# A change to a kernel

A Trainium2 kernel in raw Bass. Each change is traced through the code before it is run; then its result is given, and at the end why.

## The inputs

From the reference program:

~~~python
D_MODEL = 1024
BATCH = 1
SEQ = 2048
DEPTH = 1
D_MIX = D_MODEL
D_LRU = D_MIX // 2
D_HY = D_MIX - D_LRU
LRU_HEADS = 8
LRU_HEAD_DIM = D_LRU // LRU_HEADS
LRU_CONV = 4
LRU_C = 8.0
HY_ORDER = 2
HY_CONV = 3
HY_BANDS = 16
HY_EMB = 2 * HY_BANDS + 1
HY_FFN = 64
HY_FAST_DECAY_PCT = 0.3
HY_SLOW_DECAY_PCT = 1.5
HY_DECAY_TARGET = 1e-2
D_IN = 2 * D_LRU + (HY_ORDER + 1) * D_HY
N_GROUPS = 4
EXPERTS_PER_GROUP = 8
N_EXPERTS = N_GROUPS * EXPERTS_PER_GROUP
TOP_K = 2
D_EXPERT = D_MODEL // 2
MOE_BLOCK = 128
EPS = 1e-6
kernel_name = "hybrid_lru_hyena_hmoe_encoder"
~~~

The reference program's inputs, by name, type and shape:

~~~text
x: float32 [1, 2048, 1024]
norm_mix_g: float32 [1, 1024]
w_in: float32 [1, 1024, 2560]
lru_conv_w: float32 [1, 4, 512]
lru_conv_b: float32 [1, 512]
lru_wr_f: float32 [1, 8, 64, 64]
lru_br_f: float32 [1, 512]
lru_wi_f: float32 [1, 8, 64, 64]
lru_bi_f: float32 [1, 512]
lru_lambda_f: float32 [1, 512]
lru_wr_b: float32 [1, 8, 64, 64]
lru_br_b: float32 [1, 512]
lru_wi_b: float32 [1, 8, 64, 64]
lru_bi_b: float32 [1, 512]
lru_lambda_b: float32 [1, 512]
hy_conv_w: float32 [1, 3, 1536]
hy_conv_b: float32 [1, 1536]
hy_filt_w1: float32 [1, 33, 64]
hy_filt_b1: float32 [1, 64]
hy_filt_freq1: float32 [1, 64]
hy_filt_w2: float32 [1, 64, 64]
hy_filt_b2: float32 [1, 64]
hy_filt_freq2: float32 [1, 64]
hy_filt_w3: float32 [1, 64, 2048]
hy_skip: float32 [1, 2, 512]
grp_norm_lru_g: float32 [1, 512]
grp_norm_hy_g: float32 [1, 512]
w_out: float32 [1, 1024, 1024]
norm_ffn_g: float32 [1, 1024]
router_group_w: float32 [1, 1024, 4]
router_group_b: float32 [1, 4]
router_expert_w: float32 [1, 1024, 32]
router_expert_b: float32 [1, 32]
exp_w1: float32 [1, 32, 1024, 512]
exp_w3: float32 [1, 32, 1024, 512]
exp_w2: float32 [1, 32, 512, 1024]
norm_final_g: float32 [1024]
~~~

## The kernel

This version passes the check below. Parts that the changes do not touch are left out, as marked.

~~~python
import math
from contextlib import ExitStack
import numpy as np
import concourse.bass as bass
from concourse import mybir
from concourse.bass import ds
P = 128
SEQ, D = 2048, 1024
CH = 512
KC = D // P
CT = CH // P
NCHUNK = SEQ // 512
# ... lines 13 to 17 left out
PAIRS = N2 // 2
NT = 16
N_GROUPS, PER_GROUP = 4, 8
N_EXP = N_GROUPS * PER_GROUP
D_EXP = 512
N_BLOCKS = SEQ * 2 // P + N_EXP
# ... lines 24 to 31 left out
    def __init__(self, eng, sem, base=0):
        self.eng, self.sem, self.base, self.n = eng, sem, base, 0
# ... lines 34 to 37 left out
BASE = 16
class PhaseSemaphores:
    def __init__(self, nc, ctx, suffix=""):
        self.nc, self.ctx, self.suffix, self.from_base, self.from_zero = nc, ctx, suffix, [], []
# ... lines 42 to 55 left out
def in_place(nc, ctx, name, shape):
    offset = -(-nc.sbuf_base // 32) * 32
    low = ctx.enter_context(nc.sbuf_tensor(f"{name}_lo", shape, F32R))
    return low, nc.alloc_sbuf_tensor_at(f"{name}_raw", shape, F32, offset=offset)
def norm_and_filters(nc, dram, h_hi, h_lo, X, invn, ident, kst_out, marks):
# ... lines 61 to 65 left out
    with ExitStack() as ctx:
        sb = lambda name, shape, dt=F32: ctx.enter_context(nc.sbuf_tensor(name, shape, dt))
        sem = PhaseSemaphores(nc, ctx)
# ... lines 69 to 84 left out
        gain = sb("gain", [P, D])
# ... lines 86 to 95 left out
        ka, acc, kt0 = [kst[:, 3], split(ka1)], split(acc_flat), split(gain)
        skip = [dec[R * o:R * o + 1, 0, o, :] for o in range(2)]
        pair = lambda name: ctx.enter_context(nc.psum_tensor(name, [P, 2, CH], F32))
        pk, pa = [pair("fk0"), pair("fk1")], [pair("fp0"), pair("fp1")]
        flat = [pk[n // 2][:, n % 2, :] for n in range(4)]
        junk = pa[1].rearrange("p a n -> p (a n)")
# ... lines 102 to 108 left out
        def _(sp):
# ... lines 110 to 120 left out
            for h in range(2):
                src = dram["hy_filt_w3"].rearrange("o i (d r c) -> (o i) d r c", d=2, r=2)[:, h]
                sp.dma_start(w3[R * h:R * h + R, :, :], src).then_inc(f_in, 16)
# ... lines 124 to 146 left out
        def _(pool):
# ... lines 148 to 151 left out
            pool.memset(acc, 0.0).then_inc(summed, 1)
            for j in range(N2):
                pool.wait_ge(abs_ready, j + 1)
                pool.wait_ge(summed, j + 2)
                pool.tensor_tensor(acc, acc, ka[j % 2], ALU.add).then_inc(summed, 1)
        @block.tensor
        def _(pe):
# ... lines 159 to 209 left out
            for o in range(2):
                for c in range(CT):
                    place = (o * CT + c) * 2
# ... lines 213 to 216 left out
        def _(act):
            for g in range(GROUPS):
                act.dma_start(X[:, g * per:(g + 1) * per, :], x_t[:, g * per:(g + 1) * per, :]).then_inc(x_in[g], 16)
            def square(first, last):
                for i in range(first, last):
# ... lines 222 to 225 left out
                    act.activation(junk, X[:, i, :], ACT.Square, accum_out=ssq[:, i:i + 1]).then_inc(squares, 1)
# ... lines 227 to 230 left out
            def turned(first, last):
                for i in range(first, last):
                    act.wait_ge(tp_ready, i + 1)
                    act.activation(X[:, i, :], pa[i % 2].rearrange("p a n -> p (a n)"), ACT.Copy).then_inc(evacuated, 1)
# ... lines 235 to 251 left out
            def evacuate(i):
# ... lines 253 to 255 left out
                act.activation(kst[:, i % 3], pa[i % 2][:, :, :], ACT.Copy).then_inc(kst_ready, 1)
# ... lines 257 to 259 left out
            for j in range(2, N2):
                magnitude(j)
                evacuate(j - 2)
                if j % 2 == 0 or j == N2 - 1:
                    i = min(j // 2 - 1, NT - 1) if j < N2 - 1 else NT - 1
                    act.activation(h_hi[:, i, :], X[:, i, :], ACT.Copy).then_inc(high, 1)
# ... lines 266 to 268 left out
        def _(dve):
# ... lines 270 to 293 left out
            def low_part(i):
                dve.wait_ge(high, i + 1)
                dve.tensor_tensor(h_lo[:, i, :], X[:, i, :], h_hi[:, i, :].bitcast(F32), ALU.subtract).then_inc(low, 1)
# ... lines 297 to 333 left out
def project_and_lru(nc, dram, h_hi, h_lo, invn, ident, ps, kst_out, marks):
    with ExitStack() as ctx:
        sb = lambda name, shape, dt=F32: ctx.enter_context(nc.sbuf_tensor(name, shape, dt))
        sem = PhaseSemaphores(nc, ctx)
# ... lines 338 to 351 left out
        w_lo, w_raw = in_place(nc, ctx, "wp", [P, 2, KC, P])
# ... lines 353 to 358 left out
        I, Q = [spread_out.rearrange("p b l g n -> p (b l g n)"), hc[:, 1, :]], tst.rearrange("p t n -> p (t n)")
# ... lines 360 to 371 left out
        place, gate_place, n_fill = {}, {}, 0
# ... lines 373 to 378 left out
        after = lambda f, n=3: 4 * f + n + 1
# ... lines 380 to 384 left out
        def at_least(eng, s, count):
            if count > 0:
                eng.wait_ge(s, count)
        marks.update(weighed=weighed, xraw=xraw, WG=WG, fs=fs, mm_done=mm_done, evac=evac, tr_evac=tr_evac, xc_ready=xc_ready, sa_out=sa_out,
                     gates_done=after(gate_place[CT - 1] + 3), projected=after(place["g", CT - 1]),
                     last_chunk=lambda n: after(place["g", CT - 1], n))
        block = yield
        @block.sync
        def _(sp):
            def load_w(j):
                name, c = TILES[j]
                sp.dma_start(w_raw[:, j % 2], w_v[:, :, COLUMN[name] + c * P:COLUMN[name] + c * P + P]).then_inc(w_in[j % 2], 16)
            def load_gates(c):
                for g, name in enumerate(gates):
                    for h in range(2):
                        src = dram[name].rearrange("o h i j -> (o h) i j")[c * 2 + h]
                        sp.dma_start(WG[R * h:R * h + R, g, R * h:R * h + R], src).then_inc(wg_in, 16)
# ... lines 402 to 414 left out
            for j, t in enumerate(TILES):
                if j == len(TILES) - 1:
                    marks["early_loads"](sp)
                sp.wait_ge(mm_done, after(place[t]))
# ... lines 419 to 435 left out
        def _(pool):
# ... lines 437 to 449 left out
        def _(pe):
            def project(j):
                f, s = place[TILES[j]], j % 2
                pe.wait_ge(w_low, j + 1)
                for n in range(NCHUNK):
                    at_least(pe, evac, after(f - 1, n))
                    out = pj[n].rearrange("p (t q) -> p t q", q=P)
                    for k in range(KC):
                        cols = slice(k * P, k * P + P)
                        hi, lo = h_hi[:, 4 * n:4 * n + 4, cols], h_lo[:, 4 * n:4 * n + 4, cols]
# ... lines 460 to 519 left out
        def _(act):
            col = lambda q, c: PT[:, q, c:c + 1]
            col_of = lambda q, c, d: (PT_swapped if c and d else PT)[:, q, c:c + 1]
            def high(j):
                at_least(act, w_in[j % 2], 16 * (j // 2))
                act.activation(w_hi[:, j % 2], raw_tile(j), ACT.Copy).then_inc(w_high, 1)
# ... lines 526 to 541 left out
            def evacuate_turned(s):
                if s % 3 != 1:
                    at_least(act, tst_out, 16 * (s // 3 * 2 + (s % 3) // 2))
                for b in range(4):
                    act.wait_ge(tr_done, group(s) + b + 1)
                    act.activation(tst[:, 4 * b:4 * b + 4, :], tp[b].rearrange("p (t n) -> p t n", n=P), ACT.Copy).then_inc(tr_evac, 1)
            def evacuate_spread(c, b):
                first = c * PER_C + SPREAD
                at_least(act, sa_out[b % 2], 32 * c + 16 * (b // 2))
                for g in range(2):
                    act.wait_ge(tr_done, first + 2 * b + g + 1)
                    act.activation(spread_out[:, b % 2, :, g, :], tp[2 * b % 4 + g].rearrange("p (t n) -> p t n", n=P), ACT.Copy).then_inc(tr_evac, 1)
# ... lines 554 to 631 left out
        def _(dve):
            step = Steps(dve, steps)
            col = lambda q, c: PT[:, q, c:c + 1]
            def low(j):
                dve.wait_ge(w_high, j + 1)
                dve.tensor_tensor(w_lo[:, j % 2], raw_tile(j), w_hi[:, j % 2].bitcast(F32), ALU.subtract).then_inc(w_low, 1)
# ... lines 638 to 646 left out
            def hyena_conv(s):
                dve.wait_ge(evac, after(place[HY[s]]))
# ... lines 649 to 652 left out
            def lru_conv(c):
                dve.wait_ge(evac, after(place["x", c]))
# ... lines 655 to 676 left out
            def gate_result(c):
                by_row = lambda a: a.rearrange("p (n q) -> p n q", n=HALF)
                for n in range(NCHUNK):
                    rows = slice(n * HALF // NCHUNK, (n + 1) * HALF // NCHUNK)
                    dve.wait_ge(evac, after(place["g", c], n))
# ... lines 682 to 743 left out
def conv(nc, dram, h_at, ps, kst_out, marks):
    with ExitStack() as ctx:
        sb = lambda name, shape, dt=F32: ctx.enter_context(nc.sbuf_tensor(name, shape, dt))
        sem = PhaseSemaphores(nc, ctx)
# ... lines 748 to 757 left out
        K = 1024
        at = lambda name, shape, offset, dt=F32: nc.alloc_sbuf_tensor_at(name, shape, dt, offset=offset)
# ... lines 760 to 763 left out
        w_raw = at("wo_raw", [P, KC, D], marks["w_at"] + 32 * K)
# ... lines 765 to 803 left out
        def _(sp):
# ... lines 805 to 813 left out
            def load_wo(b):
                sp.dma_start(w_raw[:, 2 * b:2 * b + 2, :], dram["w_out"].rearrange("o (k p) n -> p (o k) n", p=P)[:, 2 * b:2 * b + 2, :]).then_inc(wo_in[b], 16)
# ... lines 816 to 858 left out
        def _(pe):
# ... lines 860 to 936 left out
        def _(act):
            def signal(n):
                for r in range(2):
# ... lines 940 to 942 left out
                    act.activation(zs[:, n % 2, r, :], pz[:, r, :], ACT.Copy).then_inc(zs_ready, 1)
            def result(n):
# ... lines 945 to 947 left out
                act.activation(qo[:, n % 2], pq[:, :, :], ACT.Copy).then_inc(q_evac, 1)
            def high(k):
                if k % 2 == 0:
                    act.wait_ge(wo_in[k // 2], 16)
                act.activation(w_hi[:, k, :], w_raw[:, k, :], ACT.Copy, scale=gAB[:, k // 4, k % 4:k % 4 + 1]).then_inc(w_high, 1)
# ... lines 953 to 962 left out
            for l in range(NT):
# ... lines 964 to 967 left out
                act.activation(spread_out[:, c % 3, l % 2 * 2, :], (pz, *pk)[l % 3][:, 0, :], ACT.Copy).then_inc(a_act, 1)
            blocks(1)
        @block.gpsimd
        def _(pool):
# ... lines 972 to 982 left out
        def _(dve):
            def products(n):
                dve.wait_ge(k_mm, n + 1)
                for r, out in ((0, by_r), (1, by_i)):
                    dve.wait_ge(zs_ready, 2 * n + r + 1)
                    if n >= 2:
                        dve.wait_ge(yr_ready, n - 1)
                        dve.wait_ge(yi_ready, n - 1)
                    dve.tensor_tensor(out[:, n % 2], pk[n % 2][:, :, :], zs[:, n % 2, r, :].unsqueeze(1).broadcast_to([P, 2, CH]), ALU.mult).then_inc(prod, 1)
                dve.wait_ge(prod, 2 * n + 2)
                if n >= 2:
                    dve.wait_ge(inv_mm, n - 1)
                both = dve.tensor_tensor(yi[:, n % 2, :], by_r[:, n % 2, 1, :], by_i[:, n % 2, 0, :], ALU.add)
                if n % PAIRS == 0:
                    both.then_inc(y0_i, 1)
                    dve.wait_ge(y0_i, n // PAIRS + 1)
                    both = dve.tensor_copy(yi[0:1, n % 2, :], by_i[0:1, n % 2, 1, :])
                both.then_inc(yi_ready, 1)
            def low(k):
                dve.wait_ge(w_high, k + 1)
                dve.scalar_tensor_tensor(out=w_lo[:, k, :], in0=w_raw[:, k, :], scalar=gAB[:, k // 4, k % 4:k % 4 + 1], in1=w_hi[:, k, :].bitcast(F32),
                                         op0=ALU.mult, op1=ALU.subtract).then_inc(w_low, 1)
# ... lines 1005 to 1038 left out
    B, Inv = np.zeros((HALF, 2, N2, 2, N2)), np.zeros((HALF, 2, N2, 2, N2))
# ... lines 1040 to 1072 left out
def output_projection(nc, dram, ident, marks):
    NL = N_GROUPS + N_EXP
    with ExitStack() as ctx:
        sb = lambda name, shape, dt=F32: ctx.enter_context(nc.sbuf_tensor(name, shape, dt))
        sem = PhaseSemaphores(nc, ctx)
# ... lines 1078 to 1096 left out
        gain = sb("gain_ffn", [P, D])
# ... lines 1098 to 1104 left out
        junk = sb("junk5", [P, D])
        st = sb("st5", [P, 2, 12])
        bank = lambda name: ctx.enter_context(nc.psum_tensor(name, [P, 512], F32))
# ... lines 1108 to 1115 left out
        def at_least(eng, s, count):
            if count > 0:
                eng.wait_ge(s, count)
        @block.sync
        def _(sp):
            load = lambda dst, src: sp.dma_start(dst, src).then_inc(par_in, 16)
# ... lines 1122 to 1127 left out
            def load_y(t):
                at_least(sp, ya_split, t - 3)
                sp.dma_start(yt[:, t % 4], dram["YT"][t].rearrange("p k n -> p (k n)")).then_inc(y_in[t % 4], 16)
# ... lines 1131 to 1167 left out
        def _(pool):
            def order_quarters(t):
                pool.wait_ge(h_ready, t + 1)
                at_least(pool, h_out, 16 * t)
                pool.tensor_copy(h_quarters[:, :, :, :], h[:, t % 2, :].rearrange("p (q a k) -> p q k a", q=4, k=KC)).then_inc(quartered, 1)
# ... lines 1173 to 1185 left out
        def _(pe):
# ... lines 1187 to 1266 left out
        def _(act):
            def first_half(t):
# ... lines 1269 to 1273 left out
                act.activation(y_hi[:, s, 0, :], yt[:, t % 4, :], ACT.Copy).then_inc(ya_round, 1)
            def second_half(t):
# ... lines 1276 to 1280 left out
                act.activation(junk[:, 0:CH], z[:, s, :], ACT.Square, accum_out=st[:, s, 8:9]).then_inc(z_squared, 1)
                act.wait_ge(z_turned, t + 1)
                act.activation(y_hi[:, s, 1, :], pz[:, :], ACT.Copy).then_inc(zb_round, 1)
            def turned(t):
                for b in range(2):
                    act.wait_ge(tr, 2 * t + b + 1)
                    at_least(act, lg_mm, t // 2)
                    act.activation(hT[:, 4 * b:4 * b + 4, t % 2, :], by_k(pt[b]), ACT.Copy).then_inc(hT_ready, 1)
                act.wait_ge(quartered, t + 1)
                act.dma_start(dram["H2"][t * P:t * P + P, :], h_quarters.rearrange("p q k a -> p (q k a)")).then_inc(h_out, 16)
            def copy_logits(n):
                act.wait_ge(lg_mm, n + 1 + n // (NT // 2 - 1))
                at_least(act, folded, n)
                act.activation(lgS[:, :], lgT, ACT.Copy).then_inc(lg_copied, 1)
            first_half(0)
            second_half(0)
            for t in range(NT):
                s, q = t % 2, t % 4
                act.wait_ge(ms_inv, t + 1)
                act.activation(st[:, s, 4:6], st[:, s, 2:4], ACT.Sqrt).then_inc(rms_ready, 1)
# ... lines 1301 to 1311 left out
                act.activation(junk[:, :], X2[:, q, :], ACT.Square, accum_out=st[:, s, 9:10]).then_inc(s2_ready, 1)
                act.wait_ge(ms2_inv, t + 1)
                act.activation(st[:, s, 7:8], st[:, s, 6:7], ACT.Sqrt).then_inc(rs2, 1)
# ... lines 1315 to 1320 left out
        def _(dve):
# ... lines 1322 to 1331 left out
            def split_a(t):
# ... lines 1333 to 1335 left out
                dve.tensor_tensor(y_lo[:, s, 0, :], yt[:, t % 4, :], y_hi[:, s, 0, :].bitcast(F32), ALU.subtract).then_inc(ya_split, 1)
            def split_b(t):
                s = t % 2
                dve.wait_ge(zb_round, t + 1)
                dve.tensor_tensor(y_lo[:, s, 1, :], pz[:, :], y_hi[:, s, 1, :].bitcast(F32), ALU.subtract).then_inc(zb_split, 1)
# ... lines 1341 to 1343 left out
            for t in range(NT):
# ... lines 1345 to 1349 left out
                dve.tensor_scalar(st[:, s, 0:1], psq[:, 0:1], 1.0 / CH, EPS, ALU.mult, ALU.add).then_inc(ms, 1)
                dve.wait_ge(ms, t + 1)
                dve.reciprocal(st[:, s, 2:4], st[:, s, 0:2]).then_inc(ms_inv, 1)
# ... lines 1353 to 1356 left out
                for c in range(2):
                    cols = slice(c * 512, (c + 1) * 512)
# ... lines 1359 to 1369 left out
                for c in range(2):
                    cols = slice(c * 512, (c + 1) * 512)
# ... lines 1372 to 1377 left out
                dve.tensor_scalar(st[:, s, 10:11], st[:, s, 9:10], 1.0 / D, EPS, ALU.mult, ALU.add).then_inc(ms2, 1)
                dve.wait_ge(ms2, t + 1)
                dve.reciprocal(st[:, s, 6:7], st[:, s, 10:11]).then_inc(ms2_inv, 1)
# ... lines 1381 to 1385 left out
                dve.scalar_tensor_tensor(out=h[:, s, :], in0=X2[:, q, :], scalar=st[:, s, 7:8],
                                         in1=gain[:, :], op0=ALU.mult, op1=ALU.mult).then_inc(h_ready, 1)
            add_bias(NT // 2 - 1)
        yield
def route(nc, marks):
    NL = N_GROUPS + N_EXP
    FAR = 99.0
    with ExitStack() as ctx:
        sem = PhaseSemaphores(nc, ctx)
# ... lines 1395 to 1397 left out
        idx_set, weight_set = sem("idx_set"), sem("weight_set")
        token_ready, picked, tables_ready, pick_ready = sem("token_ready"), sem("picked"), sem("tables_ready"), sem("pick_ready")
        marks.update(idx_set=idx_set, weight_mm=weight_mm, weight_set=weight_set)
        LG, weight, idx, spot, nblk, tables = yield sem
# ... lines 1402 to 1410 left out
        sb = lambda name, shape, dt=F32: put("xg", name, shape, dt)
        blank, token, pick = sb("blank", [P, IDX_COLS]), sb("token", [P, IDX_COLS], F16), sb("pick", [P, 4, 4, P // 4], F16)
        place_i, place = sb("place_i", [P, 2, 2, NT], I32), sb("place", [P, 2, 2, NT])
# ... lines 1414 to 1431 left out
        def _(pool):
# ... lines 1433 to 1437 left out
        def _(pe):
# ... lines 1439 to 1462 left out
        def _(act):
            act.activation(tri16[:, :], tri[:, :], ACT.Copy).then_inc(tables_ready, 1)
            act.activation(ones16[:, :], ones[:, :], ACT.Copy).then_inc(tables_ready, 1)
# ... lines 1466 to 1469 left out
            for c in range(2):
                act.wait_ge(hit, BASE + 2 * c + 2)
                act.activation(row[:, c, :, :], row16[:, c, :, :], ACT.Copy).then_inc(row_ready, 1)
        @block.vector
        def _(dve):
# ... lines 1475 to 1477 left out
            def first_max(x, m, c, onehot, n):
                place = pos8[:, 0:n].unsqueeze(1).broadcast_to([P, NT, n])
                step(dve.tensor_reduce(m[:, :], x, AX.X, ALU.max))
                tt(c, x, over_last(m[:, :], n), ALU.is_equal)
                tt(c, c, place, ALU.mult)
                step(dve.tensor_reduce(one1[:, :], c, AX.X, ALU.min))
                tt(onehot, place, over_last(one1[:, :], n), ALU.is_equal)
# ... lines 1485 to 1487 left out
            dve.tensor_tensor(e4[:, :, :], lg, over_last(m4[:, :], 4), ALU.subtract).then_inc(e_ready, 1)
# ... lines 1489 to 1493 left out
            dve.tensor_tensor(ex[:, :], m2[:, :], m1[:, :], ALU.subtract).then_inc(e_ready, 1)
            for i, o in enumerate((o1, o2)):
# ... lines 1496 to 1506 left out
            step(dve.tensor_tensor_scan(base[:, 1:], pt[:, 0:NT * N_EXP - 1], again[:, 1:], 0.0, ALU.add, ALU.mult))
# ... lines 1508 to 1510 left out
            tt(over[:, :, :], over_last(total[:, :], NT - 1), thr[:, :].unsqueeze(1).broadcast_to([P, N_EXP, NT - 1]), ALU.is_gt)
# ... lines 1512 to 1515 left out
            step(dve.tensor_copy(nblk[:, 0, :], nb[:, :]))
            step(dve.tensor_copy(nblk[:, 1, :], cum[:, :]))
            tt(cum[:, :], cum[:, :], nb[:, :], ALU.subtract)
            step(dve.tensor_scalar(cum[:, :], cum[:, :], float(P), float(LEAD * P), ALU.mult, ALU.add))
            tt(pos[:, :, :], by_t(pp), by_t(base), ALU.add)
            tt(pos[:, :, :], pos[:, :, :], cum[:, :].unsqueeze(1).broadcast_to([P, NT, N_EXP]), ALU.add)
# ... lines 1522 to 1527 left out
            step(dve.tensor_copy(place[:, :, :, :], place_i[:, :, :, :]))
            across = lambda a, n: a.unsqueeze(1).broadcast_to([P, NT, n])
            for c in range(2):
                dve.tensor_tensor(hit16[:, c, :, :], across(line[:, 0:IDX_COLS], IDX_COLS), over_last(place[:, 0, c, :], IDX_COLS), ALU.is_equal).then_inc(hit, 1)
                dve.tensor_tensor(row16[:, c, :, :], across(line[:, :], P), over_last(place[:, 1, c, :], P), ALU.is_equal).then_inc(hit, 1)
# ... lines 1533 to 1535 left out
            step(dve.tensor_tensor(g_lo[:, :, :], gates[:, :, :], g_hi[:, :, :].bitcast(F32), ALU.subtract))
# ... lines 1537 to 1542 left out
            dve.tensor_scalar(token[:, :], pr[:, 0:IDX_COLS], 1.0, 1.0, ALU.max, ALU.subtract).then_inc(token_ready, 1)
            step(dve.tensor_scalar(blank[:, :], pr[:, 0:IDX_COLS], 0.0, pad[:, 0:1], ALU.is_equal, ALU.mult))
            dve.scalar_tensor_tensor(out=spot[:, :], in0=pr[:, 0:IDX_COLS], scalar=-1.0, in1=blank[:, :], op0=ALU.add, op1=ALU.add).then_inc(idx_set, 1)
            dve.wait_ge(picked, BASE + 1)
            dve.tensor_scalar(idx.rearrange("p j n -> p (j n)"), pq[:, 0:4 * IDX_COLS], quarter[:, 0:1], None, ALU.add).then_inc(idx_set, 1)
# ... lines 1548 to 1552 left out
                dve.tensor_tensor(weight[:, :], weight[:, :], pw[:, IDX_COLS:2 * IDX_COLS], ALU.add).then_inc(weight_set, 1)
            marks["set_weight"] = set_weight
        yield
def experts(nc, dram, ident, marks):
    with ExitStack() as ctx:
        sb = lambda name, shape, dt=F32: ctx.enter_context(nc.sbuf_tensor(name, shape, dt))
        sem = PhaseSemaphores(nc, ctx)
        FT = D_EXP // P
        SLABS = KC + FT
        PAIRS, H_PAIRS = SLABS // 2, KC // 2
        raw_in = [sem(f"raw_in{r}") for r in range(PAIRS)]
        pool_passed, act_passed = sem("pool_passed"), sem("act_passed")
        xg_in, y_out, all_added = sem("xg_in", 0), sem("ye_out", 0), sem("all_added", 0)
        marks["all_added"] = all_added
        rounded, lowered, lowered_last, used = sem("w_rnd"), sem("w_low"), sem("w_low_last"), sem("w_used")
        D_PAIRS = PAIRS - 1
        spot_ready, y_added = sem("spot_ready"), sem("y_added")
        idx_ready, trx, xhi_ready, xlo_ready = sem("idx_ready"), sem("trx"), sem("xhi_ready"), sem("xlo_ready")
# ... lines 1571 to 1589 stand in the diff
        bank = lambda name: ctx.enter_context(nc.psum_tensor(name, [P, 512], F32))
        p1, p3, pta = bank("p1"), bank("p3"), bank("pta")
        py = [bank("pyy0"), bank("pyy1")]
# ... lines 1593 to 1608 stand in the diff
                    blocks_of(e2 * 2 + r, r)
                    if following:
                        following(e2 * 2 + r + 1, eng.snap(B), 1 - r)
            if following:
                blocks_of(N_EXP - 2, 0)
                following(N_EXP - 1, eng.snap(B), 1)
                blocks_of(N_EXP - 1, 1)
            return eng.snap(B)
        def clear_results(dve):
            dve.memset(py[0][:, :], 0.0)
            dve.memset(py[1][:, :], 0.0).then_inc(y_done, 1)
        marks["clear_results"] = clear_results
# ... lines 1621 to 1641 stand in the diff
                for j in range(4):
                    pool.indirect_dma_start(out=xg[:, j, :], out_offset=None, in_=quarter_rows,
                                            in_offset=bass.IndirectOffsetOnAxis(ap=idx[:, j, LEAD:LEAD + 1], axis=0)).then_inc(xg_in, 16)
            def gather(B):
                pool.tensor_copy(cur[:, :], idx[:, :, ds(B + LEAD, 1)].rearrange("p j a -> p (j a)")).then_inc(idx_ready, 1)
                pool.wait_ge(idx_ready, BASE + B)
                pool.sem_inc(pool_passed, 1)
                for j in range(4):
                    pool.indirect_dma_start(out=xg[:, j, :], out_offset=None, in_=quarter_rows,
                                            in_offset=bass.IndirectOffsetOnAxis(ap=cur[:, j:j + 1], axis=0)).then_inc(xg_in, 16)
            def gather_after(B):
                pool.wait_ge(trx, BASE + B + 1)
                pool.wait_ge(xg_in, B * 64 + 64)
                gather(B + 1)
            def scatter(B):
                pool.wait_ge(y_evac, BASE + B + 1)
                pool.tensor_copy(cur_spot[:, :], spot[:, ds(B, 1)]).then_inc(spot_ready, 1)
                pool.wait_ge(spot_ready, BASE + B + 1)
                pool.sem_inc(pool_passed, 1)
                pool.indirect_dma_start(out=rows, out_offset=bass.IndirectOffsetOnAxis(ap=cur_spot[:, :], axis=0),
# ... lines 1662 to 1669 stand in the diff
            rows = dram["X2"].rearrange("t p d -> (t p) d")
            quarter_rows = dram["H2"].rearrange("t (q d) -> (t q) d", q=4)
            pool.wait_ge(marks["idx_set"], BASE + 2)
            gather_first()
            gather_after(0)
            split_last(0, 0, 0)
            def body(e, B):
                scatter(B)
                gather_after(B + 1)
                added(B)
            B = per_block(pool, "pool", body, split_last)
# ... lines 1681 to 1684 left out
            pool.wait_ge(xg_in, B * 64 + 128)
            pool.sem_inc(pool_passed, 1)
        @block.tensor
        def _(pe):
# ... lines 1689 to 1691 left out
            def products(acc, hi, lo, k, whi, wlo, n):
                for i, (x, w) in enumerate(((hi, whi), (hi, wlo), (lo, whi))):
                    mm = pe.matmul(acc[:, :], x[:, k, :], w, start=(k == 0 and i == 0), stop=(k == n - 1 and i == 2))
                return mm
            def transpose_a():
                for k in range(FT):
                    last = pe.transpose(pta[:, k * P:(k + 1) * P], a[:, k * P:(k + 1) * P], ident[:, :])
                last.then_inc(tra, 1)
            def y(B):
                e, place = pe.snap(e1), pe.snap(place1)
                pe.wait_ge(alo_ready, BASE + B + 1)
                pe.wait_ge(y_evac, BASE + B + 1)
                for k in range(FT):
                    if k == 0:
                        pe.wait_ge(lowered, BASE + e * D_PAIRS + D_PAIRS)
# ... lines 1707 to 1726 stand in the diff
                transpose_a()
            def on(e, r):
                pe.reg_mov(e1, e)
                pe.reg_mov(place1, r * FT)
            y(per_block(pe, "pe", body, on=on))
        @block.scalar
        def _(act):
            def split_x(B):
                act.wait_ge(trx, BASE + B + 1)
                for h in range(2):
                    some = slice(4 * h, 4 * h + 4)
                    act.activation(by_j(x_hi[:, some, :]), x_turned[:, some], ACT.Copy).then_inc(xhi_ready, 1)
            def split_a(B):
                act.wait_ge(tra, BASE + B + 1)
                act.activation(a_hi[:, :, :], pta.rearrange("p (k n) -> p k n", k=FT), ACT.Copy).then_inc(ahi_ready, 1)
            def store_y(B):
                act.wait_ge(y_done, BASE + B + 1)
                act.wait_ge(y_added, BASE + B)
                for c in range(2):
                    copy = act.activation(yb[:, c * 512:(c + 1) * 512], py[c][:, :], ACT.Copy, scale=weight[:, ds(B, 1)])
# ... lines 1747 to 1774 stand in the diff
            for last in range(2):
                store_y(B + last)
            act.sem_inc(act_passed, 1)
        @block.vector
        def _(dve):
            def split_x(B):
                for h in range(2):
                    some = slice(4 * h, 4 * h + 4)
                    dve.wait_ge(xhi_ready, BASE + B * 2 + h + 1)
                    dve.tensor_tensor(by_j(x_lo[:, some, :]), x_turned[:, some], by_j(x_hi[:, some, :]).bitcast(F32), ALU.subtract).then_inc(xlo_ready, 1)
            def turn(B):
                dve.wait_ge(xg_in, B * 64 + 64)
                dve.wait_ge(xhi_ready, BASE + B * 2)
                dve.wait_ge(xlo_ready, BASE + B * 2)
                dve.transpose(xT[:, :], xg.rearrange("p j d -> p (j d)")).then_inc(trx, 1)
                dve.wait_ge(trx, BASE + B + 1)
            def split_a(B):
                dve.wait_ge(ahi_ready, BASE + B + 1)
                dve.tensor_tensor(a_lo[:, :, :], pta.rearrange("p (k n) -> p k n", k=FT), a_hi[:, :, :].bitcast(F32), ALU.subtract).then_inc(alo_ready, 1)
            def split_w(e, B, r, some=range(D_PAIRS)):
                for pair in some:
# ... lines 1796 to 1805 stand in the diff
            split_x(0)
            split_w(0, 0, 0, range(2, H_PAIRS))
            marks["set_weight"]()
            split_w(0, 0, 0, range(H_PAIRS, D_PAIRS))
            def body(e, B):
                split_a(B)
# ... lines 1812 to 1818 stand in the diff
def final_norm(nc, dram, marks):
    with ExitStack() as ctx:
        sem = PhaseSemaphores(nc, ctx)
        gain_in, o_out = sem("gain8_in", 0), sem("o_out", 0)
        x_in = [sem(f"x8_in{t}", 0) for t in range(NT)]
# ... lines 1824 to 1831 stand in the diff
        def _(sp):
            sp.wait_ge(marks["all_added"], 1)
            for t in range(NT):
                sp.dma_start(x[:, t, :], dram["X2"][t]).then_inc(x_in[t], 16)
                if t == 0:
                    sp.dma_start(gain[:, :], dram["norm_final_g"].partition_broadcast(P)).then_inc(gain_in, 16)
            for t in range(NT):
# ... lines 1839 to 1843 left out
        def _(act):
            def square(t):
# ... lines 1846 to 1848 left out
                act.activation(junk[:, t % 2, :], x[:, t, :], ACT.Square, accum_out=st[:, t, 0:1]).then_inc(squared, 1)
            square(0)
            for t in range(NT):
# ... lines 1852 to 1854 left out
                act.activation(st[:, t, 3:4], st[:, t, 2:3], ACT.Sqrt).then_inc(root, 1)
        @block.vector
        def _(dve):
            def invert(t):
                dve.wait_ge(squared, t + 1)
                dve.tensor_scalar(st[:, t, 1:2], st[:, t, 0:1], 1.0 / D, EPS, ALU.mult, ALU.add).then_inc(mean, 1)
                dve.wait_ge(mean, t + 1)
                dve.reciprocal(st[:, t, 2:3], st[:, t, 1:2]).then_inc(inverse, 1)
            invert(0)
            for t in range(NT):
# ... lines 1865 to 1869 left out
                dve.scalar_tensor_tensor(out=x[:, t, :], in0=x[:, t, :], scalar=st[:, t, 3:4], in1=gain[:, :],
                                         op0=ALU.mult, op1=ALU.mult).then_inc(o_ready, 1)
        yield
def routing_tables():
    tau, p = np.arange(NT), np.arange(P)
    return dict(tri=np.triu(np.ones((P, P), np.float32), 1), ones=np.ones((P, P), np.float32),
# ... lines 1876 to 1878 left out
                again=np.broadcast_to(np.tile((tau > 0).astype(np.float32), N_EXP), (P, N_EXP * NT)).copy())
def build(nc, dram):
    for name, shape, dt in (("L", [2, P, NT, CH], F32), ("YT", [NT, P, CT, P], F32), ("KA", [2, P, N2, CH], F32), ("SA", [2, P, N2, CH], F32), ("SI", [2, P, N2, CH], F32),
                            ("H2", [SEQ, D], F32), ("X2", [NT + 1, P, D], F32)):
        dram[name] = nc.dram_tensor(f"scratch_{name}", shape, dt, kind="Internal").ap()
    with ExitStack() as ctx:
        sb = lambda stack, name, shape, dt=F32: stack.enter_context(nc.sbuf_tensor(name, shape, dt))
        ident = sb(ctx, "ident", [P, P])
        dram["gAB"] = gAB = sb(ctx, "gAB", [P, 2, CT])
        carried = PhaseSemaphores(nc, ctx)
        kst_out = [carried(f"kst_out{s}", 0) for s in range(3)]
        marks = {"pool_dma": [carried(n, 0) for n in ("pt_swapped", "xc_exchanged", "exchanged")]}
        with ExitStack() as phase:
            h_at = -(-nc.sbuf_base // 32) * 32
            h_hi = sb(phase, "h_hi", [P, NT, D], F32R)
            h_lo, X = in_place(nc, phase, "h", [P, NT, D])
# ... lines 1895 to 1898 left out
            with nc.Block() as block:
                @block.sync
                def _(sp):
# ... lines 1902 to 1917 left out
        weight, spot = sb(ctx, "weight", [P, IDX_COLS]), sb(ctx, "spot", [P, IDX_COLS], I32)
        nblk = sb(ctx, "nblk", [P, 2, N_EXP], I32)
        xt_at = -(-nc.sbuf_base // 32) * 32
        LG = sb(ctx, "LG", [P, NT, N_GROUPS + N_EXP])
        tables = {name: sb(ctx, f"{name}_table", list(dram[name].shape)) for name in ("tri", "ones", "pos8", "thr", "tok", "quarter", "line", "again", "pad")}
        xT = nc.alloc_sbuf_tensor_at("xT", [P, D], F32, offset=xt_at)
        idx = nc.alloc_sbuf_tensor_at("idx", [P, 4, IDX_COLS], I32, offset=xt_at + 4 * D)
        assert xt_at + 4 * D + 16 * IDX_COLS <= nc.sbuf_base - 32
# ... lines 1926 to 1931 left out
        expert.send((nblk, idx, spot, weight, xT))
        routing.send((LG, weight, idx, spot, nblk, tables))
# ... lines 1934 to 1940 left out
_INS = ["x", "norm_mix_g", "w_in", "lru_conv_w", "lru_conv_b", "lru_wr_f", "lru_br_f", "lru_wi_f", "lru_bi_f", "lru_lambda_f",
        "lru_wr_b", "lru_br_b", "lru_wi_b", "lru_bi_b", "lru_lambda_b", "hy_conv_w", "hy_conv_b",
        "hy_filt_w1", "hy_filt_b1", "hy_filt_freq1", "hy_filt_w2", "hy_filt_b2", "hy_filt_freq2", "hy_filt_w3", "hy_skip",
        "grp_norm_lru_g", "grp_norm_hy_g", "w_out", "norm_ffn_g", "router_group_w", "router_group_b",
        "router_expert_w", "router_expert_b", "exp_w1", "exp_w3", "exp_w2", "norm_final_g"]
def kernel(**inputs):
    import numpy as _np
# ... lines 1948 to 1954 stand in the diff
        a = _np.ascontiguousarray(a)
        arrays[f"in_{name}_dram"] = a
        dram[name] = nc.dram_tensor(f"in_{name}_dram", a.shape, _mybir.dt.from_np(a.dtype), kind="ExternalInput").ap()
    dram["out"] = nc.dram_tensor("out_0_dram", (1, SEQ, D), F32, kind="ExternalOutput").ap()
    build(nc, dram)
    r = _run(nc, [arrays], core_ids=[0])
    return r.results[0]["out_0_dram"]
~~~

## The check

Each version is built for the chip and then run in the instruction-level simulator with its race detector on. The run must end, and the outputs must be finite and agree with the reference within bounds. A version can fail by a data race, a semaphore race, a deadlock, NaN or inf, wrong values, a read of memory that it has not written, or a refusal by the build. The simulator fills memory that was never written with NaN and refuses most reads of bytes that still belong to an earlier tile.

## Change 1, to the kernel above

~~~diff
--- before.py
+++ after.py
@@ -1571,19 +1571,19 @@
         s_ready, a_ready, tra, ahi_ready, alo_ready, y_done, y_evac = (
             sem(n) for n in ("s_ready", "a_ready", "tra", "ahi_ready", "alo_ready", "y_done", "y_evac"))
         nblk, idx, spot, weight, xT = yield sem
-        marks["raw_at"] = -(-nc.sbuf_base // 32) * 32
-        raw = sb("w_raw", [P, SLABS, D])
-        slabs = raw.rearrange("p s d -> p (s d)").rearrange("p (r c t f) -> p r c t f", c=2, t=2, f=D_EXP)
-        marks["wh_at"] = -(-nc.sbuf_base // 32) * 32
-        wh = [sb("wh_hi", [P, KC, D], F32R), sb("wh_lo", [P, KC, D], F32R)]
-        marks["wy_at"] = nc.sbuf_base
-        wy = [sb("wy_hi", [P, 2 * FT, D], F32R), sb("wy_lo", [P, 2 * FT, D], F32R)]
+        marks["low_at"] = -(-nc.sbuf_base // 32) * 32
+        wh_lo, wh_raw = in_place(nc, ctx, "wh", [P, 2, H_PAIRS, 4, D_EXP])
+        wy_lo, wy_raw = in_place(nc, ctx, "wy", [P, 2 * FT, D])
+        marks["high_at"] = nc.sbuf_base
+        wh_hi = sb("wh_hi", [P, 2, H_PAIRS, 4, D_EXP], F32R)
+        marks["wy_at"] = nc.sbuf_base - 4 * KC * D
+        wy_hi = sb("wy_hi", [P, 2 * FT, D], F32R)
         marks["wy_end"] = nc.sbuf_base
         cur, cur_spot = sb("curidx", [P, 4], I32), sb("curspot", [P, 1], I32)
         marks["xg_at"] = nc.sbuf_base
         xg = sb("xg", [P, 4, D // 4])
         x_hi, x_lo = sb("x_hi", [P, KC, P], F32R), sb("x_lo", [P, KC, P], F32R)
-        s1, a = sb("s1", [P, D_EXP]), sb("a", [P, D_EXP])
+        a = sb("a", [P, D_EXP])
         a_hi, a_lo = sb("a_hi", [P, FT, P], F32R), sb("a_lo", [P, FT, P], F32R)
         yb = sb("yb", [P, D])
         marks["xg_end"] = nc.sbuf_base
@@ -1593,16 +1593,18 @@
         marks["banks"] = p1, p3, bank("pidx"), bank("pweights"), bank("pquarter")
         marks["ident"] = ident
         x_turned = xT.rearrange("p (j k b) -> p k j b", j=4, k=KC)
-        by_part = lambda w, j: w[:, j:j + 2, :].rearrange("p t (c f) -> p c t f", c=2)
         by_j = lambda x: x.rearrange("p k (j b) -> p k j b", j=4)
-        def per_block(eng, name, body, following=None, on=lambda e, r: None):
+        def per_block(eng, name, body, following=None, on=None):
             B = eng.alloc_register(f"block_{name}")
             eng.reg_mov(B, 0)
             def blocks_of(e, r):
                 n = eng.value_load(nblk[0:1, 0, ds(e, 1)], min_val=1, max_val=NT)
                 with eng.Fori(0, n):
-                    body(e, eng.snap(B))
-                    on(e, r)
+                    if on:
+                        body(e, eng.snap(B), r)
+                        on(e, r)
+                    else:
+                        body(e, eng.snap(B))
                     eng.reg_add(B, B, 1)
             with eng.Fori(0, N_EXP // 2 - (1 if following else 0)) as e2:
                 for r in range(2):
@@ -1621,21 +1623,35 @@
         block = yield
         @block.sync
         def _(sp):
-            with sp.Fori(0, N_EXP) as e:
-                for pair in range(PAIRS):
-                    if pair < D_PAIRS:
-                        sp.wait_ge(lowered, BASE + (e - 1) * D_PAIRS + pair + 1)
-                    else:
-                        sp.wait_ge(lowered_last, BASE + e)
-                    j = 2 * pair
-                    if pair < H_PAIRS:
-                        for c, name in enumerate(("exp_w1", "exp_w3")):
-                            src = dram[name].rearrange("o e (p k) f -> p (o e) k f", p=P)[:, ds(e, 1), j:j + 2]
-                            sp.dma_start(slabs[:, pair, c], src.rearrange("p a k f -> p (a k) f")).then_inc(raw_in[pair], 16)
-                    else:
-                        for k in (j - KC, j - KC + 1):
-                            src = dram["exp_w2"].rearrange("o e (k p) f -> p (o e) k f", p=P)[:, ds(e, 1), k]
-                            sp.dma_start(raw[:, KC + k, :], src.rearrange("p a f -> p (a f)")).then_inc(raw_in[pair], 16)
+            def load_h(e, r, ends=None):
+                for pair in range(H_PAIRS):
+                    if ends is not None:
+                        sp.wait_ge(used, BASE + ends * KC + 2 * pair + 2 - KC)
+                    for c, name in enumerate(("exp_w1", "exp_w3")):
+                        src = dram[name].rearrange("o e (p k) f -> p (o e) k f", p=P)[:, ds(e, 1), 2 * pair:2 * pair + 2]
+                        sp.dma_start(wh_raw[:, r, pair, 2 * c:2 * c + 2, :].rearrange("p a f -> p (a f)"), src.rearrange("p a k f -> p (a k) f")).then_inc(raw_in[pair], 16)
+            def load_y(e, r, ends=None):
+                if ends is not None:
+                    sp.wait_ge(y_done, BASE + ends + 2)
+                for k in range(FT):
+                    src = dram["exp_w2"].rearrange("o e (k p) f -> p (o e) k f", p=P)[:, ds(e, 1), k]
+                    sp.dma_start(wy_raw[:, r * FT + k, :], src.rearrange("p a f -> p (a f)")).then_inc(raw_in[H_PAIRS + k // 2], 16)
+            def ends_of(e):
+                return sp.value_load(nblk[0:1, 1, ds(e, 1)], min_val=1, max_val=N_BLOCKS)
+            load_h(0, 0)
+            load_y(0, 0)
+            sp.wait_ge(marks["idx_set"], BASE + 2)
+            sp.wait_ge(xg_in, 64)
+            load_h(1, 1)
+            load_y(1, 1)
+            load_h(2, 0, ends_of(0))
+            with sp.Fori(0, N_EXP // 2 - 2) as e2:
+                for r in range(2):
+                    load_h(e2 * 2 + r + 3, 1 - r, ends_of(e2 * 2 + r + 1))
+                    load_y(e2 * 2 + r + 2, r, ends_of(e2 * 2 + r))
+            load_h(N_EXP - 1, 1, ends_of(N_EXP - 3))
+            load_y(N_EXP - 2, 0, ends_of(N_EXP - 4))
+            load_y(N_EXP - 1, 1, ends_of(N_EXP - 3))
         @block.gpsimd
         def _(pool):
             def gather_first():
@@ -1662,8 +1678,8 @@
                                         in_=yb[:, :], in_offset=None, compute_op=ALU.add).then_inc(y_out, 16)
             def split_last(e, B, r):
                 pool.wait_ge(rounded, BASE + e * PAIRS + PAIRS)
-                hi, lo = (v[:, r * FT + 2:r * FT + 4, :] for v in wy)
-                pool.tensor_tensor(lo, raw[:, SLABS - 2:SLABS, :], hi.bitcast(F32), ALU.subtract).then_inc(lowered_last, 1)
+                hi, lo, raw = (v[:, r * FT + 2:r * FT + 4, :] for v in (wy_hi, wy_lo, wy_raw))
+                pool.tensor_tensor(lo, raw, hi.bitcast(F32), ALU.subtract).then_inc(lowered_last, 1)
             def added(B):
                 pool.wait_ge(y_out, B * 16 + 16)
                 pool.sem_inc(y_added, 1)
@@ -1707,20 +1723,21 @@
                     elif k == 2:
                         pe.wait_ge(lowered_last, BASE + e + 1)
                     for c in range(2):
-                        whi, wlo = (w[:, ds(place + k, 1), c * 512:(c + 1) * 512].rearrange("p a n -> p (a n)") for w in wy)
+                        whi, wlo = (w[:, ds(place + k, 1), c * 512:(c + 1) * 512].rearrange("p a n -> p (a n)") for w in (wy_hi, wy_lo))
                         mm = products(py[c], a_hi, a_lo, k, whi, wlo, FT)
                 mm.then_inc(y_done, 1)
             pe.wait_ge(a_ready, BASE + 1)
             transpose_a()
-            def body(e, B):
+            def body(e, B, r):
                 pe.wait_ge(a_ready, BASE + B + 1)
                 for k in range(KC):
                     if k % 4 == 0:
                         pe.wait_ge(xlo_ready, BASE + B * 2 + k // 4 + 1)
                     if k % 2 == 0:
                         pe.wait_ge(lowered, BASE + e * D_PAIRS + k // 2 + 1)
-                    for acc, cols in ((p1, slice(0, D_EXP)), (p3, slice(D_EXP, 2 * D_EXP))):
-                        mm = products(acc, x_hi, x_lo, k, wh[0][:, k, cols], wh[1][:, k, cols], KC)
+                    for c, acc in enumerate((p1, p3)):
+                        whi, wlo = (w[:, r, k // 2, 2 * c + k % 2, :] for w in (wh_hi, wh_lo))
+                        mm = products(acc, x_hi, x_lo, k, whi, wlo, KC)
                     mm.then_inc(used, 1)
                 y(B)
                 pe.wait_ge(a_ready, BASE + B + 2)
@@ -1747,28 +1764,26 @@
                 copy.then_inc(y_evac, 1)
             def split_w(e, B, r, some=range(PAIRS)):
                 for pair in some:
-                    j = 2 * pair
                     act.wait_ge(raw_in[pair], BASE + (e + 1) * 32)
                     if pair < H_PAIRS:
-                        act.wait_ge(used, BASE + B * KC + j + 2 - KC)
-                        act.activation(by_part(wh[0], j), slabs[:, pair], ACT.Copy).then_inc(rounded, 1)
+                        hi, raw = (w[:, r, pair] for w in (wh_hi, wh_raw))
                     else:
-                        act.wait_ge(y_done, BASE + B + 1)
-                        act.activation(wy[0][:, r * FT + j - KC:r * FT + j - KC + 2, :], raw[:, j:j + 2, :], ACT.Copy).then_inc(rounded, 1)
+                        hi, raw = (w[:, r * FT + 2 * (pair - H_PAIRS):r * FT + 2 * (pair - H_PAIRS) + 2, :] for w in (wy_hi, wy_raw))
+                    act.activation(hi, raw, ACT.Copy).then_inc(rounded, 1)
             split_w(0, 0, 0, range(H_PAIRS))
             split_x(0)
             act.wait_ge(marks["weight_mm"], BASE + 1)
             split_w(0, 0, 0, range(H_PAIRS, PAIRS))
             act.wait_ge(marks["weight_set"], BASE + 1)
             act.wait_ge(a_ready, BASE + 1)
-            act.activation(s1[:, 0:1], a[:, 0:1], ACT.Silu).then_inc(act_passed, 1)
+            act.activation(yb[:, 0:1], a[:, 0:1], ACT.Silu).then_inc(act_passed, 1)
             act.wait_ge(act_passed, BASE + 1)
             def body(e, B):
                 split_a(B)
                 store_y(B)
                 act.wait_ge(used, BASE + B * KC + KC)
                 act.wait_ge(a_ready, BASE + B + 1)
-                act.activation(s1[:, :], p1[:, :], ACT.Silu).then_inc(s_ready, 1)
+                act.activation(a[:, :], p1[:, :], ACT.Silu).then_inc(s_ready, 1)
                 split_x(B + 1)
             B = per_block(act, "act", body, split_w)
             split_a(B)
@@ -1796,10 +1811,10 @@
                     j = 2 * pair
                     dve.wait_ge(rounded, BASE + e * PAIRS + pair + 1)
                     if pair < H_PAIRS:
-                        dve.tensor_tensor(by_part(wh[1], j), slabs[:, pair], by_part(wh[0], j).bitcast(F32), ALU.subtract).then_inc(lowered, 1)
+                        dve.tensor_tensor(wh_lo[:, r, pair], wh_raw[:, r, pair], wh_hi[:, r, pair].bitcast(F32), ALU.subtract).then_inc(lowered, 1)
                     else:
-                        hi, lo = (v[:, r * FT + j - KC:r * FT + j - KC + 2, :] for v in wy)
-                        dve.tensor_tensor(lo, raw[:, j:j + 2, :], hi.bitcast(F32), ALU.subtract).then_inc(lowered, 1)
+                        hi, lo, raw = (v[:, r * FT + j - KC:r * FT + j - KC + 2, :] for v in (wy_hi, wy_lo, wy_raw))
+                        dve.tensor_tensor(lo, raw, hi.bitcast(F32), ALU.subtract).then_inc(lowered, 1)
             dve.memset(a[:, :], 0.0).then_inc(a_ready, 1)
             split_w(0, 0, 0, range(2))
             turn(0)
@@ -1812,7 +1827,7 @@
                 turn(B + 1)
                 dve.wait_ge(s_ready, BASE + B + 1)
                 dve.wait_ge(tra, BASE + B + 1)
-                dve.tensor_tensor(a[:, :], p3[:, :], s1[:, :], ALU.mult).then_inc(a_ready, 1)
+                dve.tensor_tensor(a[:, :], p3[:, :], a[:, :], ALU.mult).then_inc(a_ready, 1)
                 split_x(B + 1)
             split_a(per_block(dve, "dve", body, split_w))
         yield
@@ -1824,8 +1839,8 @@
         squared, mean, inverse, root, o_ready = (sem(n, 0) for n in ("f_squared", "f_mean", "f_inverse", "f_root", "f_out"))
         yield sem
         at = lambda name, shape, offset: nc.alloc_sbuf_tensor_at(name, shape, F32, offset=offset)
-        x, junk = at("xfin", [P, NT, D], marks["wh_at"]), at("junk8", [P, 2, D], marks["raw_at"])
-        gain, st = at("gain_fin", [P, D], marks["raw_at"] + 8 * D), at("st8", [P, NT, 4], marks["raw_at"] + 12 * D)
+        x, junk = at("xfin", [P, NT, D], marks["low_at"]), at("junk8", [P, 2, D], marks["high_at"])
+        gain, st = at("gain_fin", [P, D], marks["high_at"] + 8 * D), at("st8", [P, NT, 4], marks["high_at"] + 12 * D)
         out_t = dram["out"].rearrange("o (n l g) d -> l g n (o d)", g=2, l=NT)
         block = yield
         @block.sync
@@ -1948,7 +1963,7 @@
     import concourse.bacc as _bacc
     from concourse import mybir as _mybir
     from concourse.bass_utils import run_bass_kernel_spmd as _run
-    nc = _bacc.Bacc("TRN2", target_bir_lowering=False, num_devices=1)
+    nc = _bacc.Bacc("TRN2", target_bir_lowering=False, num_devices=1, dynamic_dma_scratch_size=2048)
     arrays, dram = {}, {}
     tables = {**transform_tables(), **routing_tables()}
     for name, a in [*((n, inputs[n]) for n in _INS), *tables.items()]:
~~~

### Trace

1. The hunks in order.
 - Expert buffers: `w_raw`, `wh`, `wy` become `wh_lo/wh_raw` and `wy_lo/wy_raw` (two names over the same bytes, from `in_place`), plus `wh_hi` and `wy_hi`. `wh` gains a slot index of two. `wy_at` moves and `s1` goes.
 - `per_block`: with `on` given, the body also receives `r`.
 - SP: the old loop, gated by `lowered` and `lowered_last`, is replaced by `load_h`, `load_y` and `ends_of`, gated by `used` and `y_done`. `raw_in[pair]` is still incremented.
 - Pool `split_last`: new operands.
 - PE: `y` and `body` read the new tensors, with `r`.
 - ACT `split_w`: the `used` and `y_done` waits are gone. Silu goes into `a`, and the warm-up Silu into `yb`.
 - DVE: in-place low parts, and `a = p3 * a`.
 - `final_norm`: new offsets.
 - Build: `dynamic_dma_scratch_size=2048`.

2. Space. Before: raw 48 KiB, wh 64, wy 64, s1 2, so 178 KiB. After: wh_lo 64, wy_lo 32, wh_hi 64, wy_hi 32, so 192 KiB. Growth is 14336 bytes. The Trainium skill gives 16 KiB per partition as the descriptor carveout; cutting it to 2048 frees 16384 - 2048 = 14336 bytes. The two cancel exactly, apart from 32-byte rounding. Whether a smaller carveout suits every pool DMA rests on left-out lines. The printed gathers are four of 128 rows, and nothing printed contradicts it.

3. Region for routing. `wy_at = nc.sbuf_base - 4 * KC * D` is taken after `wh_hi`, so it steps back 32768 bytes, to the start of `wh_hi` slot 1. With `wy_hi` the region is 64 KiB, the same as before. `wh_hi` slot 1 is first written by ACT `split_w(1, ...)`, after `act.wait_ge(marks["weight_set"], BASE + 1)`. The xg region shrinks by 2 KiB and `a` slides down by 2 KiB; the placements there are left out, so no claim follows.

4. Load shapes. The destination `wh_raw[:, r, pair, 2 * c:2 * c + 2, :].rearrange("p a f -> p (a f)")` is [128, 1024]. The source after `"p a k f -> p (a k) f"` is [128, 2, 512]. Both hold 1024 elements per partition, in the same order. Would the builder refuse unequal ranks of equal size? Nothing printed says so, and the Trainium skill does not say; this stays an open risk. PE index `2 * c + k % 2` in pair `k // 2` matches that order.

5. Are the block ends right? `nblk[:, 1, :]` is copied from `cum` before `cum - nb`, so it is the inclusive end. For `load_h(2, 0, ends_of(0))` with two blocks in expert 0: `used >= BASE + 2*8 + 2*pair + 2 - 8`; pair 0 gives BASE+10, i.e. block 1 past k=1. That is the last reader of slot 0, pair 0. SP reads `nblk` after `idx_set >= BASE + 2`, which DVE increments after the `nblk` copies.

6. `load_y`: `clear_results` gives `y_done` one, and `y(B)` in body B computes the block before. After body B the count is BASE+B+2. The last block of expert e, `ends - 1`, is done in body `ends`, so `BASE + ends + 2` is exact.

7. Could SP hang? Middle trip: `load_h(3, 1, ends(1))` needs the last block of expert 1 through its `used` increments. `load_y(2, 0, ends(0))` follows, and needs only the first block of expert 1. ACT needs expert 2's weights after expert 1's blocks, and PE reaches those `used` counts without them. The last trip is followed by explicit loads for experts 30 and 31. No cycle appears.

8. `a` in place of `s1`. ACT Silu into `a` at block B waits `used >= BASE + B*KC + KC`; PE issued `transpose_a` of the earlier block before those matmuls, and the skill states that matmuls complete in program order. DVE's in-place product waits `s_ready`. The warm-up write to `yb[:, 0:1]` is completed by the wait on `act_passed`.

9. In-place low parts: ACT reads raw and then increments `rounded`; DVE and Pool wait on `rounded` before overwriting the same bytes. `rounded` counts run in pair order, six per expert.

10. Now the waits that left SP. Old: `sp.wait_ge(lowered, BASE + (e - 1) * D_PAIRS + pair + 1)` before loading expert e. The low part of e-1 exists only after ACT saw `raw_in[pair]` full for e-1. So each `raw_in[pair]` had one expert's loads in flight. New: does anything hold expert 1's loads until expert 0's have landed? `load_h(0, 0)` issues two DMAs on each `raw_in[0..3]`. SP then waits `idx_set >= BASE + 2` and `xg_in >= 64`, then `load_h(1, 1)` issues two more on the same semaphores.

11. `idx_set` comes from routing on DVE, after `picked`. `xg_in` comes from `gather_first` on Pool, after `idx_set`. The printed parts of neither chain consume `raw_in`. ACT's first wait is `raw_in[pair] >= BASE + 32 = 48`. With four DMAs outstanding, the base 16 plus 32 can be made from partial increments of all four: for instance 10 and 10 from expert 0, 6 and 6 from expert 1. Typical timing would land expert 0 well before routing ends, but no wait orders it.

12. Is it perhaps only the first trip? `load_h(2, 0, ends_of(0))` waits only for PE to finish expert 0. Expert 1's loads may still be in flight, since nothing of expert 1 has been consumed. ACT then waits `raw_in[pair] >= BASE + 64` for expert 1, while expert 2's increments on the same semaphore can arrive. In the loop, `load_h(3)` waits for expert 1's end, while expert 2's loads are unconfirmed. So the overlap recurs throughout.

13. Does issue on one SP queue order them? No: the skill's DMA page says completion is not FIFO per issuing engine, and warns that two DMAs in flight sharing one semaphore let a wait pass early; it wants one semaphore per in-flight slot. The surrounding code observes this: `w_in[j % 2]` and `y_in[t % 4]` are per slot, and `gather_after` waits `xg_in, B * 64 + 64` before the next gather. `raw_in[pair]` is indexed by pair only, while the buffer now has slot `r`.

14. `final_norm`: `xfin` takes the 64 KiB of `wh_lo`, and `junk8`, `gain_fin`, `st8` lie in `wh_hi`. SP waits `all_added`, which follows the last scatter and so the last PE reads.

15. Weighing. The structural fault is the shared `raw_in[pair]` with two experts' loads outstanding; it is present on the first wait for expert 0 and on later ones, and a detector of ambiguous waits should report it whatever the timing. Data consequences (ACT reading a slot whose DMA has not landed) stem from the same wait. A builder refusal over the unequal ranks in step 4, or over scratch, would come earlier but is unsupported. The forecast is a semaphore race on `raw_in`.

Verdict before the run: it fails with a semaphore race (chance of passing: 14 in 100).

### Result

The version failed with a semaphore race.

~~~text
SemaphoreRace: SP (I-9933) increments semaphore 113:raw_in0 from 48 to 64 and is not ordered after Activation (I-11403)'s wait for it >= 48, which can be met by SP (I-9919) (incremented it to 32), SP (I-9920) (incremented it to 48) and also by SP (I-9920) (incremented it to 48) and this update: on hardware the wait may pass after either.
~~~

## Trying a fix

Steps 10 to 13 found it: expert 0's increments, I-9919 and I-9920, take `raw_in0` to 48 for Activation's wait I-11403; SP's next increment, 48 to 64, is expert 1's. SP must await the previous expert's count on each `raw_in`, in `load_h` and `load_y`; that needs no new semaphore.

~~~diff
--- before.py
+++ after.py
@@ -1626,4 +1626,6 @@
             def load_h(e, r, ends=None):
                 for pair in range(H_PAIRS):
+                    if r or ends is not None:
+                        sp.wait_ge(raw_in[pair], BASE + e * 32)
                     if ends is not None:
                         sp.wait_ge(used, BASE + ends * KC + 2 * pair + 2 - KC)
@@ -1635,4 +1637,6 @@
                     sp.wait_ge(y_done, BASE + ends + 2)
                 for k in range(FT):
+                    if k % 2 == 0 and (r or ends is not None):
+                        sp.wait_ge(raw_in[H_PAIRS + k // 2], BASE + e * 32)
                     src = dram["exp_w2"].rearrange("o e (k p) f -> p (o e) k f", p=P)[:, ds(e, 1), k]
                     sp.dma_start(wy_raw[:, r * FT + k, :], src.rearrange("p a f -> p (a f)")).then_inc(raw_in[H_PAIRS + k // 2], 16)
~~~

Each expert adds 32 per `raw_in`, so `BASE + e * 32` means that every earlier load has landed, and expert e's increments come after all that ACT's previous wait counted. The new waits depend only on issued DMAs, so they add no cycle. The other slot is still filled ahead. Remaining risks are SP's registers for the loop expressions and a hidden fault in overlaid routing tiles, whose placements are left out. Chance of passing: 77 in 100.

The patched version passed the check.

The run confirms that the SP waits remove the reported race and bring no deadlock or wrong value in the simulator; the patched version was not run on a chip. They cure the fault with more order than the slots need: two experts' loads of one pair no longer overlap in flight, and a late one holds up SP's later loads. Semaphores per slot would keep that overlap. In `load_y` only the new waits of `load_y(1, 1)` add order: from expert 2 on, the `y_done` wait already follows `alo_ready` and `ahi_ready` of a block of the previous expert, and ACT raises that `ahi_ready` after its `raw_in` waits for that expert. No run tested the `load_y` hunk alone.

## Why change 1 failed

The deciding rule is the Trainium skill's DMA page: two DMAs in flight on one semaphore can fill each other's count, seen on trn2 as stale data. Before the change, SP's waits on `lowered` and `lowered_last` kept one expert's loads in flight on each semaphore. On trn2 hardware ACT could therefore read weights that have not landed; this version was not run there.

The trace in hindsight. The forecast made before the first run was right. Steps 10 and 11 decided it, and step 12 extends it correctly to later experts for the `load_h` semaphores, though the run stopped at the first. On the two `load_y` semaphores only expert 1's loads can overlap the previous expert's, because the later ones wait for `y_done`.

One label is false: step 7's "Middle trip: `load_h(3, 1, ends(1))`" is the first loop trip, since `e2 * 2 + r + 3` is 3 at e2 = 0, r = 0. Its no-cycle finding is unaffected.

The doubts of steps 2 and 4, scratch size and unequal ranks, are settled for the build and the simulator by the patched version, which was built and passed with both. Whether a scratch of 2048 bytes suits every Pool DMA on a chip was not tested. Step 14 rests on left-out lines for what increments `all_added`; step 11's claim about the routing chain covers printed lines only.

To carry over. When a change lets the next load into a second buffer slot start before the first slot's load has been consumed, check that the DMA semaphore is split by slot too, or that the next load waits until the first has landed, or that each wait counts every load that can then be in flight. If a removed wait was what kept one load per semaphore in flight, look for another wait that now does so.
